# A change to a kernel

A Trainium2 kernel in raw Bass. Each change is traced through the code before it is run; then its result is given, and at the end why.

## The inputs

From the reference program:

~~~python
D_MODEL = 1024
BATCH = 1
SEQ = 1024
DEPTH = 1
MEM_LEN = 256
EPS = 1e-6
CONV_WIDTH = 3
A_WIDTH = D_MODEL // 2
HEAD_DIM = 64
ATTN_WIDTH = D_MODEL // 2
N_Q_HEADS = ATTN_WIDTH // HEAD_DIM
N_KV_HEADS = N_Q_HEADS // 4
KV_WIDTH = N_KV_HEADS * HEAD_DIM
WINDOW = 128
BLOCK = 128
ROPE_THETA = 500000.0
ROT_DIM = HEAD_DIM // 4
MEM_HEADS = 4
MEM_HEAD_DIM = D_MODEL // 8
MEM_WIDTH = MEM_HEADS * MEM_HEAD_DIM
N_BRANCHES = 3
IN_SIZES = (A_WIDTH, A_WIDTH, A_WIDTH, A_WIDTH,
            ATTN_WIDTH, KV_WIDTH, KV_WIDTH, ATTN_WIDTH,
            MEM_WIDTH, MEM_WIDTH,
            N_BRANCHES * D_MODEL)
IN_WIDTH = sum(IN_SIZES)
kernel_name = "hybrid_gated_conv_swa_memxattn_block"
_drawn_inputs = setup_inputs
def setup_inputs(seed: int = 0) -> dict:
    key = jax.random.key(seed)
    ks = jax.random.split(key, 14)
    f32 = jnp.float32
    nrm = lambda k, shape, fan_in: jax.random.normal(k, shape, f32) * (fan_in ** -0.5)
    gain = lambda k, shape: 1.0 + 0.05 * jax.random.normal(k, shape, f32)
    return {
        "x": jax.random.normal(ks[0], (BATCH, SEQ, D_MODEL), f32),
        "mem": jax.random.normal(ks[1], (BATCH, MEM_LEN, D_MODEL), f32),
        "g_pre": gain(ks[2], (DEPTH, D_MODEL)),
        "w_in": nrm(ks[3], (DEPTH, D_MODEL, IN_WIDTH), D_MODEL),
        "w_conv": nrm(ks[4], (DEPTH, CONV_WIDTH, A_WIDTH), CONV_WIDTH),
        "attn_sink": 0.5 * jax.random.normal(ks[5], (DEPTH, N_Q_HEADS), f32),
        "g_mem": gain(ks[6], (DEPTH, D_MODEL)),
        "w_mem_kv": nrm(ks[7], (DEPTH, D_MODEL, 2 * MEM_WIDTH), D_MODEL),
        "w_up_a": nrm(ks[8], (DEPTH, A_WIDTH, D_MODEL), A_WIDTH),
        "w_up_b": nrm(ks[9], (DEPTH, ATTN_WIDTH, D_MODEL), ATTN_WIDTH),
        "w_up_m": nrm(ks[10], (DEPTH, MEM_WIDTH, D_MODEL), MEM_WIDTH),
        "w_out": nrm(ks[11], (DEPTH, D_MODEL, D_MODEL), D_MODEL),
        "g_post": gain(ks[12], (DEPTH, D_MODEL)),
    }
def setup_inputs(seed=0):
    import zlib
    import numpy as np
    out = dict(_drawn_inputs(seed))
    spreads = {}
    factors = {'attn_sink': 64.0, 'g_mem': 8.0, 'w_up_b': 5.012}
    for name, (base, spread) in spreads.items():
        noise = np.random.default_rng([zlib.crc32(name.encode()), seed]).standard_normal(out[name].shape)
        drawn = base * np.exp(spread * noise) if base else spread * noise
        out[name] = __import__('jax').numpy.asarray(drawn.astype(out[name].dtype))
    for name, factor in factors.items():
        out[name] = (out[name] * factor).astype(out[name].dtype)
    return out
~~~

## The kernel

This version passes the check below. Parts that the changes do not touch are left out, as marked.

~~~python
from contextlib import ExitStack, contextmanager
import numpy as np
import concourse.bass as bass
from concourse import mybir
P = 128
D = 1024
SEQ = 1024
KC = D // P
NB = SEQ // P
HALF = 512
AW = D // 2
AC = AW // P
HEAD = 64
GROUP = 4
HEADS = 8
MEM = 256
MHEADS = 4
WIN = 3 * P
EPS = 1e-6
ROPE_THETA = 500000.0
ROT = HEAD // 4
F32 = mybir.dt.float32
F32R = mybir.dt.float32r
ALU = mybir.AluOpType
ACT = mybir.ActivationFunctionType
AX = mybir.AxisListType
T_QKV = 0
T_CONV = T_QKV + 2 + AC
T_MA = T_CONV + 4 * AC
T_ZB = T_MA + 2 * KC
T_MQ = T_ZB + AC
T_MEM = T_MQ + AC
T_MB = T_MEM + 2 * MHEADS
T_ZM = T_MB + 2 * KC
T_MM = T_ZM + AC
T_OUT = T_MM + 2 * KC
Q0, K0, V0, QZ0, P0, PT0, VW0, SIG0, AREA_A = 0, 4096, 5120, 6144, 7168, 8704, 10240, 11008, 12288
MK0, MV0, MX0, MNH0, MNL0 = 4096, 5120, 6144, 8192, 10240
MP0, MPT0, MPH0, MQZ0 = 6144, 7168, 8192, 9216
GP0, TO0 = 8192, 9216
QRAW0, SWAP0, COS0, SIN0, ROT0, VT0 = 0, 1024, 2048, 3072, 4096, 5120
CU0, CS0, TA0 = 2048, 6144, 7168
def await_count(eng, sem, count):
    if not (isinstance(count, int) and count == 0):
        eng.wait_ge(sem, count)
class Chain:
    def __init__(self, eng, sem):
        self.eng, self.sem, self.base, self.inside, self.turn = eng, sem, 0, 0, None
    def link(self, ins):
        self.inside += 1
        ins.then_inc(self.sem, 1)
        at = self.base + self.inside
        if self.turn is not None:
            i, first, per = self.turn
            at = (i - first) * per + at if first else i * per + at
        self.eng.wait_ge(self.sem, at)
    @contextmanager
    def loop(self, first, end, per):
        self.base, self.inside = self.base + self.inside, 0
        with self.eng.Fori(first, end) as i:
            self.turn = (i, first, per)
            yield i
        assert self.inside == per, (self.inside, per)
        self.base, self.inside, self.turn = self.base + per * (end - first), 0, None
def hybrid_layer(nc, x, mem, w8, wup, wmem, wout, g_pre, g_mem, g_post, w_conv, sink,
                 cos, sin, mask, ident_in, out):
    ctx = ExitStack()
    with ctx:
        def sb(name, shape, dt=F32):
            return ctx.enter_context(nc.sbuf_tensor(name, shape, dt))
        def psum(name, shape):
            return ctx.enter_context(nc.psum_tensor(name, shape, F32))
        def sem(name):
            return ctx.enter_context(nc.semaphore(name))
        h_hi = sb("h_hi", [P, KC, SEQ], F32R)
        h_lo = sb("h_lo", [P, KC, SEQ], F32R)
        y_hi = sb("y_hi", [P, AC, SEQ], F32R)
        y_lo = sb("y_lo", [P, AC, SEQ], F32R)
        area_m = sb("area_m", [P, KC * SEQ])
        raw = sb("raw", [P, 2, D])
        w_hi = sb("w_hi", [P, 2, D], F32R)
        w_lo = sb("w_lo", [P, 2, D], F32R)
        with nc.sbuf_tensor("area_a", [P, AREA_A], F32) as area_a:
            pass
        area_r = sb("area_r", [P, AREA_A], F32R)
        maskb = sb("maskb", [P, 5 * P])
        ident = sb("ident", [P, P])
        gpre = sb("gpre", [P, KC])
        gmem = sb("gmem", [P, KC])
        wconv = sb("wconv", [P, 3, AC])
        sinkb = sb("sinkb", [P, HEADS])
        st = sb("st", [P, 12, 8])
        merged = area_m[:, :].rearrange("p (k s) -> p k s", k=KC)
        qT = area_a[:, Q0:K0].rearrange("p (c s) -> p c s", c=AC)
        kT = area_a[:, K0:K0 + SEQ]
        vtok = area_a[:, V0:V0 + SEQ].rearrange("p (b d) -> p b d", b=NB)
        qz = area_a[:, QZ0:QZ0 + 2 * GROUP * P].rearrange("p (g h q) -> p g h q", g=2, h=GROUP)
        probs = area_a[:, P0:P0 + GROUP * WIN].rearrange("p (h k) -> p h k", h=GROUP)
        probsT = area_a[:, PT0:PT0 + 3 * GROUP * P].rearrange("p (j h q) -> p j h q", j=3, h=GROUP)
        vwin = area_a[:, VW0:VW0 + 3 * 2 * P].rearrange("p (j g d) -> p j g d", j=3, g=2)
        sig = area_a[:, SIG0:SIG0 + SEQ]
        conv_c = area_m[:, CS0:CS0 + SEQ]
        conv_cu = area_m[:, CU0:CU0 + SEQ + 2]
        conv_t = area_m[:, TA0:TA0 + SEQ]
        q_raw = area_m[:, QRAW0:QRAW0 + SEQ]
        q_swap = area_m[:, SWAP0:SWAP0 + SEQ]
        cosb = area_m[:, COS0:COS0 + SEQ]
        sinb = area_m[:, SIN0:SIN0 + SEQ]
        rot_t = area_m[:, ROT0:ROT0 + SEQ]
# ... lines 110 to 127 left out
        sa = psum("sa", [P, 3, HALF])
# ... lines 129 to 141 left out
        var_made, root_made, xs_made = sem("var_made"), sem("root_made"), sem("xs_made")
        x_turned, h_hi_made, h_made = sem("x_turned"), sem("h_hi_made"), sem("h_made")
        hi_made, lo_made = sem("hi_made"), sem("lo_made")
        tile_done = sem("tile_done")
        up_half_done = sem("up_half_done")
        drained = [sem(f"drained{p}") for p in range(2)]
        swapped, roped = sem("swapped"), sem("roped")
        v_turned, v_made = sem("v_turned"), sem("v_made")
        sig_made, y_made, y_hi_made, y_ready = sem("sig_made"), sem("y_made"), sem("y_hi_made"), sem("y_ready")
        q_staged, v_staged = sem("q_staged"), sem("v_staged")
        scored, masked, nm_ready, exped = sem("scored"), sem("masked"), sem("nm_ready"), sem("exped")
        p_ready, turned, pt_act, pt_dve = sem("p_ready"), sem("turned"), sem("pt_act"), sem("pt_dve")
        pv_done, o_taken = sem("pv_done"), sem("o_taken")
        memx_ready, mem_turned, mn_made = sem("memx_ready"), sem("mem_turned"), sem("mn_made")
        mq_staged, mscored, mnm_ready, mexped = sem("mq_staged"), sem("mscored"), sem("mnm_ready"), sem("mexped")
        mp_ready, mturned, merged_done = sem("mp_ready"), sem("mturned"), sem("merged_done")
        wo_hi_made, wo_lo_made = sem("wo_hi_made"), sem("wo_lo_made")
        mb_hi_made, mb_lo_made = sem("mb_hi_made"), sem("mb_lo_made")
        out_half_done = sem("out_half_done")
# ... lines 161 to 164 left out
        def _(sp):
            for b in range(NB):
                sp.dma_start(area_m[:, b * D:(b + 1) * D], x[b * P:(b + 1) * P, :]).then_inc(x_landed[b], 16)
                if b == 1:
                    sp.dma_start(ident[:, :], ident_in).then_inc(ident_landed, 16)
# ... lines 170 to 182 left out
            def merge_loads(sp, i, t0, w8_0, up0):
                sp.wait_ge(lo_made, 2 * i + (t0 - 1))
                sp.dma_start(raw[:, 0, :], w8[i + w8_0]).then_inc(raw_landed[0], 16)
                sp.wait_ge(lo_made, 2 * i + t0)
                sp.dma_start(raw[:, 1, 0:AW], wup[i + up0]).then_inc(raw_landed[1], 16)
# ... lines 188 to 219 left out
            with sp.Fori(0, NB // 2 - 1) as i:
                for p in range(2):
                    sp.wait_ge(out_ready, 2 * i + (p + 1))
                    sp.dma_start(out[bass.ds((2 * i + p) * P, P), :], tout[:, p, :]).then_inc(stored[p], 16)
                    sp.dma_start(raw[:, p, :], x[bass.ds((2 * i + (p + 2)) * P, P), :]).then_inc(xres_landed[p], 16)
            sp.wait_ge(out_ready, NB - 1)
            sp.dma_start(out[SEQ - 2 * P:SEQ - P, :], tout[:, 0, :]).then_inc(stored[0], 16)
# ... lines 227 to 233 left out
        def _(pool):
            def low_part(p, nth, width=D):
                pool.wait_ge(hi_made, nth)
                nc.gpsimd.tensor_tensor(w_lo[:, p, 0:width], raw[:, p, 0:width], w_hi[:, p, 0:width].bitcast(F32),
                                        ALU.subtract).then_inc(lo_made, 1)
            low_part(0, 1)
            pool.wait_ge(x_turned, 8)
# ... lines 241 to 250 left out
        def _(pe):
            def product(t_half, p, chunks, src_hi, src_lo, nth, first=0, last=None, ready=None):
                last = 2 * chunks if last is None else last
                if first == 0:
                    await_count(pe, drained[p], t_half)
                for step in range(first, last):
                    half, k = divmod(step, chunks)
# ... lines 258 to 269 left out
                    elif k == chunks - 1 and chunks == AC:
                        mm.then_inc(up_half_done, 1)
            def from_h(i, t0, q=0, first=0, last=None, ready=None):
                product((t0 + q) // 2 + i, q % 2, KC, h_hi, h_lo, 2 * i + (t0 + q + 1),
                        first, last, ready)
            def from_y(i, t0, first=0, last=None):
                product(t0 // 2 + i, 1, AC, y_hi, y_lo, 2 * i + (t0 + 2), first, last)
            spare = [sa[:, 0, :], sa[:, 1, :], sa[:, 2, :], pv[:, :]]
            def turn_x(n):
                half, k = divmod(n, KC)
                if k == 0:
                    pe.wait_ge(xs_made, 2 * half + 2)
                if n >= 4:
                    pe.wait_ge(h_made, n - 3)
                for b in range(4):
                    src = area_m[:, (4 * half + b) * D + k * P:(4 * half + b) * D + (k + 1) * P]
                    mm = pe.transpose(spare[n % 4][:, b * P:(b + 1) * P], src, ident[:, :])
                mm.then_inc(x_turned, 1)
            def turn_then_wait(step):
                if step % KC == 0:
                    for n in range(step, step + 4):
                        turn_x(n)
                elif step % KC <= 4:
                    turn_x(step + 3)
                pe.wait_ge(h_made, step + 1)
            pe.wait_ge(ident_landed, 32)
            for q in range(2 + AC):
                p = q % 2
                from_h(0, T_QKV, q, ready=turn_then_wait if q == 0 else None)
                if q == 2:
                    pe.wait_ge(drained[1], 1)
                    for n in range(2):
                        for b in range(4):
                            mm = pe.transpose(sa[:, n, b * P:(b + 1) * P],
                                              vT[:, (4 * n + b) * P:(4 * n + b + 1) * P], ident[:, :])
                        mm.then_inc(v_turned, 1)
            def conv_tile(j, q):
                product(2 * j + (T_CONV + q) // 2, q % 2, KC, h_hi, h_lo, 4 * j + (T_CONV + q + 1))
            with pe.Fori(0, AC - 1) as j:
                for q in range(4):
                    conv_tile(j, q)
            def scores(i, g, window):
                if g == 0:
                    pe.wait_ge(q_staged, i + 1)
                for h in range(GROUP):
                    b = h % 2
                    if h < 2:
                        await_count(pe, pt_dve, 2 * i + g)
                        await_count(pe, pt_act, 4 * i + 2 * g)
                        pe.wait_ge(v_made, 2)
                    else:
                        pe.wait_ge(masked, 8 * i + (4 * g + h - 1))
                    pe.matmul(sa[:, b, 0:WIN], qz[:, g, h, :], window, start=True, stop=True).then_inc(scored, 1)
            def turn_probs(i, g):
                pe.wait_ge(p_ready, 2 * i + (g + 1))
                for j, bank in enumerate((2, 0, 1)):
                    for h in range(GROUP):
                        mm = pe.transpose(sa[:, bank, h * P:(h + 1) * P], probs[:, h, j * P:(j + 1) * P], ident[:, :])
                    mm.then_inc(turned, 1)
            def values(i, g):
                if g == 0:
                    pe.wait_ge(v_staged, i + 1)
                    await_count(pe, o_taken, i)
                for j in range(3):
                    if j == 1:
                        pe.wait_ge(pt_dve, 2 * i + (g + 1))
                    else:
                        pe.wait_ge(pt_act, 4 * i + (2 * g + 1 + j // 2))
                    mm = pe.matmul(pv[:, :], vwin[:, j, g, :], probsT[:, j, :, :].rearrange("p h q -> p (h q)"),
                                   start=(g == 0 and j == 0), stop=(g == 1 and j == 2))
                mm.then_inc(pv_done, 1)
            def merge_a(i, window, first=False):
                if not first:
                    scores(i, 0, window)
                    values(i - 1, 1)
                from_h(i, T_MA, 0, 0, 10)
                turn_probs(i, 0)
                from_h(i, T_MA, 0, 10, 12)
                scores(i, 1, window)
                values(i, 0)
                from_h(i, T_MA, 0, 12)
                if first:
                    pe.wait_ge(y_ready, AC)
                from_y(i, T_MA, 0, 6)
                turn_probs(i, 1)
                from_y(i, T_MA, 6)
            for q in range(3):
                conv_tile(AC - 1, q)
            scores(0, 0, kT[:, 0:WIN])
            conv_tile(AC - 1, 3)
            merge_a(0, kT[:, 0:WIN], first=True)
            with pe.Fori(1, NB - 1) as i:
                merge_a(i, kT[:, bass.ds((i - 1) * P, WIN)])
            merge_a(NB - 1, kT[:, SEQ - WIN:SEQ])
            values(NB - 1, 1)
            with pe.Fori(0, AC // 2) as i:
                for q in range(2):
                    from_h(i, T_ZB, q)
            for q in range(AC):
                from_h(0, T_MQ, q)
                if q == 1:
                    pe.wait_ge(memx_ready, 1)
                    for n in range(4):
# ... lines 373 to 437 left out
            with pe.Fori(0, KC) as i:
                from_h(i, T_MM)
                pe.wait_ge(y_ready, 3 * AC)
                from_y(i, T_MM)
            def out_block(i, p, first=False, last=False):
                b_no = 2 * i + p
                pe.wait_ge(drained[p], T_OUT // 2 + i)
# ... lines 445 to 468 left out
        def _(act):
            def split_next(p, t_half, nth):
                act.wait_ge(raw_landed[p], 16 * t_half + 16)
                nc.scalar.activation(w_hi[:, p, :], raw[:, p, :], ACT.Copy).then_inc(hi_made, 1)
            def after_tile(t0, per, i, p):
                act.wait_ge(tile_done, per * i + (t0 + 1))
                split_next(p, (per // 2) * i + (t0 + 2) // 2, per * i + (t0 + 3))
            act.wait_ge(st_cleared, 1)
            nc.scalar.activation(st[:, 11, 0:1], st[:, 10, 0:1], ACT.Sqrt)
            def high_of_h(n):
                half, k = divmod(n, KC)
                bank = [sa[:, 0, :], sa[:, 1, :], sa[:, 2, :], pv[:, :]][n % 4]
                act.wait_ge(x_turned, n + 1)
                nc.scalar.activation(h_hi[:, k, half * HALF:(half + 1) * HALF], bank, ACT.Identity,
                                     scale=gpre[:, k:k + 1]).then_inc(h_hi_made, 1)
            def square_sum(b):
                act.wait_ge(x_landed[b], 16)
                nc.scalar.activation(area_a[:, b * D:(b + 1) * D], area_m[:, b * D:(b + 1) * D],
                                     ACT.Square, accum_out=st[:, 0, b:b + 1]).then_inc(ssq_act, 1)
            def roots(pair):
                cols = slice(2 * pair, 2 * pair + 2)
                act.wait_ge(var_made, pair + 1)
                nc.scalar.activation(st[:, 2, cols], st[:, 1, cols], ACT.Sqrt).then_inc(root_made, 1)
# ... lines 492 to 511 left out
            for q in range(2 + AC):
# ... lines 513 to 516 left out
                else:
                    n = q if q == 0 else q - 1
                    if n:
                        act.wait_ge(roped, n)
                    else:
                        act.wait_ge(rope_landed, 48)
# ... lines 523 to 527 left out
                                      q_raw[row + half_rot:row + ROT, :]).then_inc(swapped, 16)
                        act.dma_start(q_swap[row + half_rot:row + ROT, :],
                                      q_raw[row:row + half_rot, :]).then_inc(swapped, 16)
                split_next(p, (q + 2) // 2, q + 3)
                if q == 2:
                    for n in range(2):
                        act.wait_ge(v_turned, n + 1)
                        nc.scalar.copy(vtok[:, 4 * n:4 * n + 4, :],
                                       sa[:, n, :].rearrange("p (b d) -> p b d", b=4)).then_inc(v_made, 1)
            def conv_tiles(j):
                act.wait_ge(tile_done, 4 * j + (T_CONV + 1))
                act.wait_ge(drained[1], 2 * j + T_CONV // 2)
                nc.scalar.copy(conv_c, pm[:, 0, :]).then_inc(drained[0], 1)
                split_next(0, 2 * j + (T_CONV + 2) // 2, 4 * j + (T_CONV + 3))
                after_tile(T_CONV + 1, 4, j, 1)
                after_tile(T_CONV + 2, 4, j, 0)
            def conv_z(j):
                act.wait_ge(tile_done, 4 * j + (T_CONV + 4))
                act.wait_ge(drained[1], 2 * j + (T_CONV // 2 + 1))
                nc.scalar.activation(sig, pm[:, 1, :], ACT.Sigmoid).then_inc(sig_made, 1)
                split_next(1, 2 * j + (T_CONV + 5) // 2, 4 * j + (T_CONV + 6))
                act.wait_ge(y_made, j + 1)
                nc.scalar.activation(y_hi[:, j, :], sig, ACT.Copy).then_inc(y_hi_made, 1)
            with act.Fori(0, AC - 1) as j:
                conv_tiles(j)
                conv_z(j)
            def exps(i, g):
                act.wait_ge(nm_ready, 2 * i + (g + 1))
                nc.scalar.activation(st[:, 4, 4:8], st[:, 4, 0:4], ACT.Exp)
                for h in range(GROUP):
                    ins = nc.scalar.activation(probs[:, h, :], probs[:, h, :], ACT.Exp,
                                               bias=st[:, 3, h:h + 1], accum_out=st[:, 5, h:h + 1])
                ins.then_inc(exped, 1)
            def take_probs(i, g):
                await_count(act, pv_done, 2 * i + g)
                for n, (j, bank) in enumerate(((0, 2), (2, 1))):
                    act.wait_ge(turned, 6 * i + (3 * g + j + 1))
                    nc.scalar.copy(probsT[:, j, :, :],
                                   sa[:, bank, :].rearrange("p (h q) -> p h q", h=GROUP)).then_inc(pt_act, 1)
            def merge_a(i):
                take_probs(i, 0)
                exps(i, 1)
                act.wait_ge(tile_done, 2 * i + (T_MA + 1))
                act.wait_ge(drained[1], i + T_MA // 2)
                nc.scalar.activation(sig, pm[:, 0, :], ACT.Sigmoid).then_inc(drained[0], 1)
                split_next(0, i + (T_MA + 2) // 2, 2 * i + (T_MA + 3))
                take_probs(i, 1)
                act.wait_ge(tile_done, 2 * i + (T_MA + 2))
                split_next(1, i + (T_MA + 2) // 2, 2 * i + (T_MA + 4))
            conv_tiles(AC - 1)
            exps(0, 0)
            conv_z(AC - 1)
            act.wait_ge(y_ready, AC)
            merge_a(0)
            with act.Fori(1, NB) as i:
                exps(i, 0)
                merge_a(i)
            def gated(i, q, t0, n0):
                p = q
                act.wait_ge(tile_done, 2 * i + (t0 + q + 1))
                act.wait_ge(y_ready, 2 * i + (n0 + q))
                nc.scalar.activation(sig, pm[:, p, :], ACT.Sigmoid).then_inc(sig_made, 1)
                split_next(p, i + (t0 + q + 2) // 2, 2 * i + (t0 + q + 3))
                act.wait_ge(y_made, 2 * i + (n0 + q + 1))
                nc.scalar.activation(y_hi[:, 2 * i + q, :], sig, ACT.Copy).then_inc(y_hi_made, 1)
            act.wait_ge(drained[1], T_ZB // 2)
            with act.Fori(0, AC // 2) as i:
                for q in range(2):
                    gated(i, q, T_ZB, AC)
# ... lines 597 to 609 left out
            with act.Fori(0, KC) as i:
                act.wait_ge(mnm_ready, i + 1)
                for h in range(MHEADS):
                    ins = nc.scalar.activation(mprobs[:, h, :], sa[:, h // 2, (h % 2) * MEM:(h % 2 + 1) * MEM],
                                               ACT.Exp, bias=st[:, 3, h:h + 1], scale=float(P) ** -0.5,
                                               accum_out=st[:, 5, h:h + 1])
                ins.then_inc(mexped, 1)
                act.wait_ge(tile_done, 2 * i + (T_MB + 1))
                nc.scalar.activation(sig, pm[:, 0, :], ACT.Sigmoid).then_inc(drained[0], 1)
# ... lines 619 to 621 left out
                nc.scalar.copy(mprobsT[:, 0, :, :],
                               sa[:, 0, :].rearrange("p (h q) -> p h q", h=MHEADS)).then_inc(pt_act, 1)
                act.wait_ge(tile_done, 2 * i + (T_MB + 2))
                split_next(1, i + (T_MB + 2) // 2, 2 * i + (T_MB + 4))
            act.wait_ge(merged_done, KC)
            with act.Fori(0, AC // 2) as i:
                for q in range(2):
                    gated(i, q, T_ZM, 2 * AC)
            def gate_m(i, more):
                act.wait_ge(tile_done, 2 * i + (T_MM + 1))
                act.wait_ge(merged_done, i + KC)
                nc.scalar.activation(sig, pm[:, 0, :], ACT.Sigmoid).then_inc(drained[0], 1)
                if more:
                    split_next(0, i + (T_MM + 2) // 2, 2 * i + (T_MM + 3))
                    act.wait_ge(tile_done, 2 * i + (T_MM + 2))
                    split_next(1, i + (T_MM + 2) // 2, 2 * i + (T_MM + 4))
# ... lines 638 to 641 left out
            def wout_high(steps):
                for n in steps:
                    act.wait_ge(wout_landed[n // KC], 16)
                    nc.scalar.activation(wo_hi[:, n * HALF:(n + 1) * HALF], wout_raw[:, n * HALF:(n + 1) * HALF],
                                         ACT.Copy).then_inc(wo_hi_made, 1)
            def merged_high(p, at, k0=0, k1=KC):
                dst = mb_hi[:, (p * KC + k0) * P:(p * KC + k1) * P].rearrange("p (k q) -> p k q", k=k1 - k0)
                nc.scalar.activation(dst, merged[:, k0:k1, at], ACT.Copy).then_inc(mb_hi_made, 1)
            merged_high(0, slice(0, P), 0, KC - 1)
            wout_high(range(2))
# ... lines 652 to 655 left out
            merged_high(1, slice(P, 2 * P))
            def out_block(i, p, more, last=False):
                if last:
                    act.wait_ge(out_half_done, 1)
# ... lines 660 to 680 left out
        def _(dve):
            chain = Chain(dve, dve_chain)
            link = chain.link
            def inv_root(var, root, r, t):
                link(nc.vector.reciprocal(r, root))
                link(nc.vector.tensor_tensor(t, r, r, ALU.mult))
                link(nc.vector.tensor_tensor(t, t, var, ALU.mult))
                link(nc.vector.tensor_scalar(t, t, -0.5, 1.5, ALU.mult, ALU.add))
                link(nc.vector.tensor_tensor(r, r, t, ALU.mult))
            nc.vector.memset(st[:, :, :], 0.0).then_inc(st_cleared, 1)
            dve.wait_ge(st_cleared, 1)
            def scale_pair(pair):
                cols = slice(2 * pair, 2 * pair + 2)
                dve.wait_ge(ssq_act, 2 * pair + 2)
                nc.vector.tensor_scalar(st[:, 1, cols], st[:, 0, cols], 1.0 / D, EPS, ALU.mult,
                                        ALU.add).then_inc(var_made, 1)
                dve.wait_ge(var_made, pair + 1)
                dve.wait_ge(root_made, pair + 1)
                inv_root(st[:, 1, cols], st[:, 2, cols], st[:, 9, cols], st[:, 10, cols])
                for b in range(2 * pair, 2 * pair + 2):
                    ins = nc.vector.tensor_scalar(area_m[:, b * D:(b + 1) * D], area_m[:, b * D:(b + 1) * D],
                                                  st[:, 9, b:b + 1], None, ALU.mult)
                ins.then_inc(xs_made, 1)
            scale_pair(0)
            scale_pair(1)
            dve.wait_ge(ident_landed, 32)
            for n in range(2 * KC):
# ... lines 708 to 715 left out
                nc.vector.scalar_tensor_tensor(out=h_lo[:, k, cols], in0=bank, scalar=gpre[:, k:k + 1],
                                               in1=h_hi[:, k, cols].bitcast(F32), op0=ALU.mult,
                                               op1=ALU.subtract).then_inc(h_made, 1)
            dve.wait_ge(rope_landed, 48)
            for n in range(1 + AC):
                dst = kT if n == 0 else qT[:, n - 1, :]
                dve.wait_ge(drained[0 if n == 0 else (n + 1) % 2], 1 if n == 0 else (n + 1) // 2 + 1)
                link(nc.vector.tensor_tensor(dst, q_raw, cosb, ALU.mult))
                dve.wait_ge(swapped, 64 * (n + 1))
                link(nc.vector.tensor_tensor(rot_t, q_swap, sinb, ALU.mult))
                nc.vector.tensor_tensor(dst, dst, rot_t, ALU.add).then_inc(roped, 1)
            dve.wait_ge(small_landed, 64)
            nc.vector.memset(conv_cu[:, 0:1], 0.0)
            link(nc.vector.memset(conv_cu[:, SEQ + 1:SEQ + 2], 0.0))
            def tap_weight(j, tap):
                return wconv[:, tap, j:j + 1] if isinstance(j, int) else wconv[:, tap, bass.ds(j, 1)]
            def conv_tiles(j):
                dve.wait_ge(tile_done, 4 * j + (T_CONV + 2))
                dve.wait_ge(drained[0], 2 * j + (T_CONV // 2 + 1))
                nc.vector.tensor_tensor(conv_cu[:, 1:SEQ + 1], pm[:, 1, :], conv_c, ALU.mult).then_inc(drained[1], 1)
                dve.wait_ge(drained[1], 2 * j + (T_CONV // 2 + 1))
                link(nc.vector.tensor_scalar(conv_t, conv_cu[:, 0:SEQ], tap_weight(j, 0), None, ALU.mult))
                for tap in (1, 2):
                    link(nc.vector.scalar_tensor_tensor(out=conv_t, in0=conv_cu[:, tap:tap + SEQ],
                                                        scalar=tap_weight(j, tap), in1=conv_t,
                                                        op0=ALU.mult, op1=ALU.add))
                dve.wait_ge(tile_done, 4 * j + (T_CONV + 3))
                nc.vector.tensor_tensor(conv_t, pm[:, 0, :], conv_t, ALU.mult).then_inc(drained[0], 1)
            def conv_z(j):
                dve.wait_ge(sig_made, j + 1)
                dve.wait_ge(drained[0], 2 * j + (T_CONV // 2 + 2))
                nc.vector.tensor_tensor(sig, pm[:, 1, :], sig, ALU.mult).then_inc(drained[1], 1)
                dve.wait_ge(drained[1], 2 * j + (T_CONV // 2 + 2))
                nc.vector.tensor_tensor(sig, conv_t, sig, ALU.mult).then_inc(y_made, 1)
                dve.wait_ge(y_hi_made, j + 1)
                nc.vector.tensor_tensor(y_lo[:, j, :], sig, y_hi[:, j, :].bitcast(F32),
                                        ALU.subtract).then_inc(y_ready, 1)
                dve.wait_ge(y_ready, j + 1)
            with chain.loop(0, AC - 1, 3) as j:
                conv_tiles(j)
                conv_z(j)
            nc.vector.memset(qz[HEAD:P, 0, :, :], 0.0)
            nc.vector.memset(qz[0:HEAD, 1, :, :], 0.0)
            nc.vector.memset(vwin[:, :, 0, HEAD:P], 0.0)
            link(nc.vector.memset(vwin[:, :, 1, 0:HEAD], 0.0))
            def stage_q(at):
                link(nc.vector.tensor_copy(qz[0:HEAD, 0, :, :], qT[0:HEAD, :, at]))
                nc.vector.tensor_copy(qz[HEAD:P, 1, :, :], qT[HEAD:P, :, at]).then_inc(q_staged, 1)
            def softmax_head(i, g, mask_at):
                for h in range(GROUP):
                    dve.wait_ge(scored, 8 * i + (4 * g + h + 1))
                    nc.vector.memset(st[:, 11, GROUP * g + h:GROUP * g + h + 1], 0.0)
                    nc.vector.tensor_tensor_reduce(
                        out=probs[:, h, :], in0=sa[:, h % 2, 0:WIN], in1=maskb[:, mask_at:mask_at + WIN],
                        scale=float(HEAD) ** -0.5, scalar=-3.0e38, op0=ALU.add, op1=ALU.max,
                        accum_out=st[:, 0, h:h + 1]).then_inc(masked, 1)
                dve.wait_ge(masked, 8 * i + (4 * g + 4))
                sinks = sinkb[:, GROUP * g:GROUP * g + GROUP]
                link(nc.vector.tensor_tensor(st[:, 1, 0:4], st[:, 0, 0:4], sinks, ALU.max))
                link(nc.vector.tensor_scalar(st[:, 3, 0:4], st[:, 1, 0:4], -1.0, None, ALU.mult))
                nc.vector.tensor_tensor(st[:, 4, 0:4], sinks, st[:, 3, 0:4], ALU.add).then_inc(nm_ready, 1)
            def softmax_tail(i, g):
                dve.wait_ge(exped, 2 * i + (g + 1))
                link(nc.vector.tensor_tensor(st[:, 5, 4:8], st[:, 5, 0:4], st[:, 4, 4:8], ALU.add))
                link(nc.vector.reciprocal(st[:, 6, 0:4], st[:, 5, 4:8]))
                for h in range(GROUP):
                    ins = nc.vector.tensor_scalar(probs[:, h, :], probs[:, h, :], st[:, 6, h:h + 1], None, ALU.mult)
                ins.then_inc(p_ready, 1)
            def take_probs(i, g):
                dve.wait_ge(turned, 6 * i + (3 * g + 2))
                await_count(dve, pv_done, 2 * i + g)
                nc.vector.tensor_copy(probsT[:, 1, :, :],
                                      sa[:, 0, :].rearrange("p (h q) -> p h q", h=GROUP)).then_inc(pt_dve, 1)
            def take_output(i, at):
                dve.wait_ge(pv_done, 2 * i + 2)
                nc.vector.tensor_copy(qT[:, :, at], pv[:, :].rearrange("p (c q) -> p c q", c=AC)).then_inc(o_taken, 1)
            def merge_a(i, window, mask_at, before, after):
                if before is not None:
                    take_output(i - 1, before)
                link(nc.vector.tensor_copy(vwin[:, :, 0, 0:HEAD], vtok[:, window, 0:HEAD]))
                nc.vector.tensor_copy(vwin[:, :, 1, HEAD:P], vtok[:, window, HEAD:P]).then_inc(v_staged, 1)
                softmax_tail(i, 0)
                take_probs(i, 0)
                softmax_head(i, 1, mask_at)
                softmax_tail(i, 1)
                if after is not None:
                    stage_q(after)
                take_probs(i, 1)
            def gate_up_a(i):
                dve.wait_ge(tile_done, 2 * i + (T_MA + 2))
                dve.wait_ge(drained[0], i + (T_MA // 2 + 1))
                at = i if isinstance(i, int) else bass.ds(i, 1)
                nc.vector.tensor_tensor(merged[:, at, :], sig, pm[:, 1, :], ALU.mult).then_inc(drained[1], 1)
            LINKS_A = 10
            dve.wait_ge(v_made, 2)
            stage_q(slice(0, P))
            conv_tiles(AC - 1)
            softmax_head(0, 0, 2 * P)
            conv_z(AC - 1)
            merge_a(0, slice(0, 3), 2 * P, None, slice(P, 2 * P))
            with chain.loop(1, NB - 1, LINKS_A) as i:
                softmax_head(i, 0, P)
                gate_up_a(i - 1)
                merge_a(i, bass.ds(i - 1, 3), P, bass.ds((i - 1) * P, P), bass.ds((i + 1) * P, P))
            softmax_head(NB - 1, 0, 0)
            gate_up_a(NB - 2)
            merge_a(NB - 1, slice(NB - 3, NB), 0, slice((NB - 2) * P, (NB - 1) * P), None)
            take_output(NB - 1, slice((NB - 1) * P, SEQ))
            gate_up_a(NB - 1)
            dve.wait_ge(o_taken, NB)
            def gated(i, q, t0, n0):
                p = q
                dve.wait_ge(sig_made, 2 * i + (n0 + q + 1))
                nc.vector.tensor_tensor(sig, pm[:, p, :], sig, ALU.mult).then_inc(drained[p], 1)
                dve.wait_ge(drained[p], i + ((t0 + q) // 2 + 1))
                at = bass.ds(2 * i + q, 1)
                nc.vector.tensor_tensor(sig, qT[:, at, :], sig, ALU.mult).then_inc(y_made, 1)
                dve.wait_ge(y_hi_made, 2 * i + (n0 + q + 1))
                nc.vector.tensor_tensor(y_lo[:, at, :], sig, y_hi[:, at, :].bitcast(F32),
                                        ALU.subtract).then_inc(y_ready, 1)
                dve.wait_ge(y_ready, 2 * i + (n0 + q + 1))
            with dve.Fori(0, AC // 2) as i:
# ... lines 838 to 848 left out
            for b in range(2):
                ins = nc.vector.tensor_scalar(memx[:, b, :], memx[:, b, :], st[:, 9, b:b + 1], None, ALU.mult)
            ins.then_inc(memx_ready, 1)
            def take_mq(q):
                dve.wait_ge(tile_done, T_MQ + q + 1)
                nc.vector.tensor_copy(qT[:, q, :], pm[:, q % 2, :]).then_inc(drained[q % 2], 1)
            take_mq(0)
            take_mq(1)
            for n in range(4):
                dve.wait_ge(mem_turned, n + 1)
                bank = [sa[:, 0, :], sa[:, 1, :], sa[:, 2, :], pv[:, :]][n]
                for kk in range(2):
                    k, part = 2 * n + kk, bank[:, kk * MEM:(kk + 1) * MEM]
                    link(nc.vector.tensor_scalar(mn_hi[:, k, :], part, gmem[:, k:k + 1], None, ALU.mult))
                    ins = nc.vector.scalar_tensor_tensor(out=mn_lo[:, k, :], in0=part, scalar=gmem[:, k:k + 1],
                                                         in1=mn_hi[:, k, :].bitcast(F32), op0=ALU.mult,
                                                         op1=ALU.subtract)
                ins.then_inc(mn_made, 1)
            def memory_low(n):
                width = AW if n == T_MB + 1 - T_MEM else D
                dve.wait_ge(lo_made, T_MEM + n)
                dve.wait_ge(hi_made, T_MEM + n + 1)
                nc.vector.tensor_tensor(w_lo[:, n % 2, 0:width], raw[:, n % 2, 0:width],
                                        w_hi[:, n % 2, 0:width].bitcast(F32), ALU.subtract).then_inc(lo_made, 1)
            take_mq(2)
            memory_low(0)
# ... lines 875 to 879 left out
            dve.wait_ge(tile_done, T_MB)
            def stage_mq(at):
                nc.vector.tensor_copy(mqz, qT[:, :, at]).then_inc(mq_staged, 1)
            def merge_in(i, t0, n0):
                dve.wait_ge(tile_done, 2 * i + (t0 + 2))
                dve.wait_ge(drained[0], i + (t0 // 2 + 1))
                nc.vector.tensor_tensor(sig, sig, pm[:, 1, :], ALU.mult).then_inc(drained[1], 1)
                dve.wait_ge(drained[1], i + (t0 // 2 + 1))
                at = i if isinstance(i, int) else bass.ds(i, 1)
                nc.vector.tensor_tensor(merged[:, at, :], merged[:, at, :], sig, ALU.add).then_inc(merged_done, 1)
            def merge_b(i, here, after):
                for b in range(2):
                    dve.wait_ge(mscored, 2 * i + (b + 1))
# ... lines 893 to 900 left out
                for h in range(MHEADS):
                    ins = nc.vector.tensor_scalar(mprobs[:, h, :], mprobs[:, h, :], st[:, 6, h:h + 1], None, ALU.mult)
                ins.then_inc(mp_ready, 1)
                dve.wait_ge(mturned, 2 * i + 2)
                dve.wait_ge(pv_done, i + 2 * NB)
                nc.vector.tensor_copy(mprobsT[:, 1, :, :],
                                      sa[:, 1, :].rearrange("p (h q) -> p h q", h=MHEADS)).then_inc(pt_dve, 1)
                merge_in(i, T_MB, 0)
                dve.wait_ge(pv_done, i + (2 * NB + 1))
                nc.vector.tensor_copy(qT[:, :, here], pv[:, :].rearrange("p (h q) -> p h q", h=MHEADS)).then_inc(o_taken, 1)
            LINKS_B = 3
            stage_mq(slice(0, P))
# ... lines 913 to 923 left out
            def wout_low(steps):
                for n in steps:
                    dve.wait_ge(wo_hi_made, n + 1)
                    nc.vector.tensor_tensor(wo_lo[:, n * HALF:(n + 1) * HALF], wout_raw[:, n * HALF:(n + 1) * HALF],
                                            wo_hi[:, n * HALF:(n + 1) * HALF].bitcast(F32),
                                            ALU.subtract).then_inc(wo_lo_made, 1)
            def merged_low(p, at, nth, k0=0, k1=KC):
                cols = slice((p * KC + k0) * P, (p * KC + k1) * P)
                dve.wait_ge(mb_hi_made, nth)
                nc.vector.tensor_tensor(mb_lo[:, cols].rearrange("p (k q) -> p k q", k=k1 - k0), merged[:, k0:k1, at],
                                        mb_hi[:, cols].bitcast(F32).rearrange("p (k q) -> p k q", k=k1 - k0),
                                        ALU.subtract).then_inc(mb_lo_made, 1)
            def last_merge(half):
                cols = slice(half * HALF, (half + 1) * HALF)
                if half == 0:
                    dve.wait_ge(up_half_done, 3 * KC)
                    link(nc.vector.tensor_tensor(sig[:, cols], sig[:, cols], pm[:, 1, cols], ALU.mult))
                else:
                    dve.wait_ge(tile_done, T_OUT)
                    nc.vector.tensor_tensor(sig[:, cols], sig[:, cols], pm[:, 1, cols], ALU.mult).then_inc(drained[1], 1)
                    dve.wait_ge(drained[1], T_OUT // 2)
                nc.vector.tensor_tensor(merged[:, KC - 1, cols], merged[:, KC - 1, cols], sig[:, cols],
                                        ALU.add).then_inc(merged_done, 1)
# ... lines 947 to 955 left out
            dve.wait_ge(gpost_landed, 16)
            def out_block(i, p, more, last=False):
                halves = [slice(0, HALF), slice(HALF, D)] if last else [slice(0, D)]
                def times_g(cols):
                    return nc.vector.tensor_tensor(tout[:, p, cols], pm[:, p, cols], gpostb[:, cols], ALU.mult)
                await_count(dve, stored[p], 16 * i)
                var, root, r, t = (st[:, n, p:p + 1] for n in (7, 8, 9, 10))
                total = st[:, 6, p:p + 1]
# ... lines 964 to 989 left out
def _units(np_, w, order):
    rows = w.shape[0]
    u = w.reshape(rows // P, P, w.shape[1] // P, P)[:, :, order, :]
    return np_.ascontiguousarray(u.transpose(2, 1, 0, 3)).reshape(len(order), P, rows)
# ... lines 994 to 1006 left out
    return cos, sin, strip, np.eye(P, dtype=np.float32)
def kernel(x, mem, g_pre, w_in, w_conv, attn_sink, g_mem, w_mem_kv, w_up_a, w_up_b, w_up_m, w_out, g_post):
# ... lines 1009 to 1030 left out
    def columns(g):
        return np.ascontiguousarray(np.asarray(g)[0].reshape(-1, P).T)
# ... lines 1033 to 1041 left out
    ins = [nc.dram_tensor(f"in_{n}", a.shape, F32, kind="ExternalInput").ap() for n, a in arrays.items()]
    out = nc.dram_tensor("out_0", (SEQ, D), F32, kind="ExternalOutput").ap()
# ... lines 1044 to 1047 left out
~~~

## The check

Each version is built for the chip and then run in the instruction-level simulator with its race detector on. The run must end, and the outputs must be finite and agree with the reference within bounds. A version can fail by a data race, a semaphore race, a deadlock, NaN or inf, wrong values, a read of memory that it has not written, or a refusal by the build. The simulator fills memory that was never written with NaN and refuses most reads of bytes that still belong to an earlier tile.

## Change 1, to the kernel above

~~~diff
--- before.py
+++ after.py
@@ -34,12 +34,13 @@
 T_ZM = T_MB + 2 * KC
 T_MM = T_ZM + AC
 T_OUT = T_MM + 2 * KC
-Q0, K0, V0, QZ0, P0, PT0, VW0, SIG0, AREA_A = 0, 4096, 5120, 6144, 7168, 8704, 10240, 11008, 12288
+Q0, K0, V0, QZ0, P0, PT0, VW0, SIG0, KH0, AREA_A = 0, 4096, 5120, 6144, 7168, 8704, 10240, 11008, 12032, 13056
 MK0, MV0, MX0, MNH0, MNL0 = 4096, 5120, 6144, 8192, 10240
 MP0, MPT0, MPH0, MQZ0 = 6144, 7168, 8192, 9216
 GP0, TO0 = 8192, 9216
 QRAW0, SWAP0, COS0, SIN0, ROT0, VT0 = 0, 1024, 2048, 3072, 4096, 5120
-CU0, CS0, TA0 = 2048, 6144, 7168
+CU0, TA0, CS0 = 2048, 4096, 5120
+QL0, KW0, KH1 = 6144, 6656, 7168
 def await_count(eng, sem, count):
     if not (isinstance(count, int) and count == 0):
         eng.wait_ge(sem, count)
@@ -76,13 +77,15 @@
         h_lo = sb("h_lo", [P, KC, SEQ], F32R)
         y_hi = sb("y_hi", [P, AC, SEQ], F32R)
         y_lo = sb("y_lo", [P, AC, SEQ], F32R)
-        area_m = sb("area_m", [P, KC * SEQ])
+        def two_names(name, shape):
+            with nc.sbuf_tensor(name, shape, F32) as as_f32:
+                pass
+            return as_f32, sb(name + "_r", shape, F32R)
+        area_m, area_mr = two_names("area_m", [P, KC * SEQ])
         raw = sb("raw", [P, 2, D])
         w_hi = sb("w_hi", [P, 2, D], F32R)
         w_lo = sb("w_lo", [P, 2, D], F32R)
-        with nc.sbuf_tensor("area_a", [P, AREA_A], F32) as area_a:
-            pass
-        area_r = sb("area_r", [P, AREA_A], F32R)
+        area_a, area_r = two_names("area_a", [P, AREA_A])
         maskb = sb("maskb", [P, 5 * P])
         ident = sb("ident", [P, P])
         gpre = sb("gpre", [P, KC])
@@ -94,7 +97,13 @@
         qT = area_a[:, Q0:K0].rearrange("p (c s) -> p c s", c=AC)
         kT = area_a[:, K0:K0 + SEQ]
         vtok = area_a[:, V0:V0 + SEQ].rearrange("p (b d) -> p b d", b=NB)
-        qz = area_a[:, QZ0:QZ0 + 2 * GROUP * P].rearrange("p (g h q) -> p g h q", g=2, h=GROUP)
+        q_stack = area_r[:, QZ0:QZ0 + 2 * GROUP * P].rearrange("p (g h q) -> p g h q", g=2, h=GROUP)
+        q_stack_f32 = area_a[:, QZ0:QZ0 + 2 * GROUP * P].rearrange("p (g h q) -> p g h q", g=2, h=GROUP)
+        q_low = area_m[:, QL0:QL0 + GROUP * P].rearrange("p (h q) -> p h q", h=GROUP)
+        k_hi = [area_r[:, KH0:KH0 + SEQ], area_mr[:, KH1:KH1 + SEQ]]
+        k_hi_f32 = [area_a[:, KH0:KH0 + SEQ], area_m[:, KH1:KH1 + SEQ]]
+        k_lo = area_r[:, K0:K0 + SEQ]
+        k_lo_window = area_mr[:, KW0:KW0 + WIN]
         probs = area_a[:, P0:P0 + GROUP * WIN].rearrange("p (h k) -> p h k", h=GROUP)
         probsT = area_a[:, PT0:PT0 + 3 * GROUP * P].rearrange("p (j h q) -> p j h q", j=3, h=GROUP)
         vwin = area_a[:, VW0:VW0 + 3 * 2 * P].rearrange("p (j g d) -> p j g d", j=3, g=2)
@@ -148,6 +157,8 @@
         swapped, roped = sem("swapped"), sem("roped")
         v_turned, v_made = sem("v_turned"), sem("v_made")
         sig_made, y_made, y_hi_made, y_ready = sem("sig_made"), sem("y_made"), sem("y_hi_made"), sem("y_ready")
+        k_split, k_doubled = sem("k_split"), sem("k_doubled")
+        q_moved = sem("q_moved")
         q_staged, v_staged = sem("q_staged"), sem("v_staged")
         scored, masked, nm_ready, exped = sem("scored"), sem("masked"), sem("nm_ready"), sem("exped")
         p_ready, turned, pt_act, pt_dve = sem("p_ready"), sem("turned"), sem("pt_act"), sem("pt_dve")
@@ -310,7 +321,9 @@
                     conv_tile(j, q)
             def scores(i, g, window):
                 if g == 0:
-                    pe.wait_ge(q_staged, i + 1)
+                    pe.wait_ge(q_moved, 32 * i + 32)
+                own = slice(g * HEAD, (g + 1) * HEAD)
+                low = k_lo[own, window] if isinstance(window, slice) else k_lo_window[own, :]
                 for h in range(GROUP):
                     b = h % 2
                     if h < 2:
@@ -319,7 +332,9 @@
                         pe.wait_ge(v_made, 2)
                     else:
                         pe.wait_ge(masked, 8 * i + (4 * g + h - 1))
-                    pe.matmul(sa[:, b, 0:WIN], qz[:, g, h, :], window, start=True, stop=True).then_inc(scored, 1)
+                    pe.matmul(sa[:, b, 0:WIN], q_stack[:, g, h, :], k_hi[g][:, window], start=True, stop=False)
+                    pe.matmul(sa[:, b, 0:WIN], q_stack[own, g, h, :], low,
+                              start=False, stop=True).then_inc(scored, 1)
             def turn_probs(i, g):
                 pe.wait_ge(p_ready, 2 * i + (g + 1))
                 for j, bank in enumerate((2, 0, 1)):
@@ -355,12 +370,13 @@
                 from_y(i, T_MA, 6)
             for q in range(3):
                 conv_tile(AC - 1, q)
-            scores(0, 0, kT[:, 0:WIN])
+            pe.wait_ge(k_doubled, 32)
+            scores(0, 0, slice(0, WIN))
             conv_tile(AC - 1, 3)
-            merge_a(0, kT[:, 0:WIN], first=True)
+            merge_a(0, slice(0, WIN), first=True)
             with pe.Fori(1, NB - 1) as i:
-                merge_a(i, kT[:, bass.ds((i - 1) * P, WIN)])
-            merge_a(NB - 1, kT[:, SEQ - WIN:SEQ])
+                merge_a(i, bass.ds((i - 1) * P, WIN))
+            merge_a(NB - 1, slice(SEQ - WIN, SEQ))
             values(NB - 1, 1)
             with pe.Fori(0, AC // 2) as i:
                 for q in range(2):
@@ -534,6 +550,10 @@
                         act.wait_ge(v_turned, n + 1)
                         nc.scalar.copy(vtok[:, 4 * n:4 * n + 4, :],
                                        sa[:, n, :].rearrange("p (b d) -> p b d", b=4)).then_inc(v_made, 1)
+                    act.wait_ge(k_split, 1)
+                    for g in range(2):
+                        own, other = slice(g * HEAD, (g + 1) * HEAD), slice((1 - g) * HEAD, (2 - g) * HEAD)
+                        act.dma_start(k_hi_f32[g][other, :], k_hi_f32[g][own, :]).then_inc(k_doubled, 16)
             def conv_tiles(j):
                 act.wait_ge(tile_done, 4 * j + (T_CONV + 1))
                 act.wait_ge(drained[1], 2 * j + T_CONV // 2)
@@ -564,24 +584,34 @@
                     act.wait_ge(turned, 6 * i + (3 * g + j + 1))
                     nc.scalar.copy(probsT[:, j, :, :],
                                    sa[:, bank, :].rearrange("p (h q) -> p h q", h=GROUP)).then_inc(pt_act, 1)
-            def merge_a(i):
+            def move_q(i):
+                act.wait_ge(q_staged, i + 1)
+                for g in range(2):
+                    own, other = slice(g * HEAD, (g + 1) * HEAD), slice((1 - g) * HEAD, (2 - g) * HEAD)
+                    act.dma_start(q_stack_f32[other, g, :, :], q_low[own, :, :]).then_inc(q_moved, 16)
+            def merge_a(i, more=True):
                 take_probs(i, 0)
                 exps(i, 1)
                 act.wait_ge(tile_done, 2 * i + (T_MA + 1))
                 act.wait_ge(drained[1], i + T_MA // 2)
                 nc.scalar.activation(sig, pm[:, 0, :], ACT.Sigmoid).then_inc(drained[0], 1)
                 split_next(0, i + (T_MA + 2) // 2, 2 * i + (T_MA + 3))
+                if more:
+                    move_q(i + 1)
                 take_probs(i, 1)
                 act.wait_ge(tile_done, 2 * i + (T_MA + 2))
                 split_next(1, i + (T_MA + 2) // 2, 2 * i + (T_MA + 4))
+            move_q(0)
             conv_tiles(AC - 1)
             exps(0, 0)
             conv_z(AC - 1)
             act.wait_ge(y_ready, AC)
             merge_a(0)
-            with act.Fori(1, NB) as i:
+            with act.Fori(1, NB - 1) as i:
                 exps(i, 0)
                 merge_a(i)
+            exps(NB - 1, 0)
+            merge_a(NB - 1, more=False)
             def gated(i, q, t0, n0):
                 p = q
                 act.wait_ge(tile_done, 2 * i + (t0 + q + 1))
@@ -724,6 +754,14 @@
                 dve.wait_ge(swapped, 64 * (n + 1))
                 link(nc.vector.tensor_tensor(rot_t, q_swap, sinb, ALU.mult))
                 nc.vector.tensor_tensor(dst, dst, rot_t, ALU.add).then_inc(roped, 1)
+                if n == 0:
+                    dve.wait_ge(roped, 1)
+                    for g in range(2):
+                        own = slice(g * HEAD, (g + 1) * HEAD)
+                        link(nc.vector.tensor_copy(k_hi[g][own, :], kT[own, :]))
+                        ins = nc.vector.tensor_tensor(k_lo[own, :], kT[own, :], k_hi_f32[g][own, :], ALU.subtract)
+                    ins.then_inc(k_split, 1)
+            dve.wait_ge(roped, 1 + AC)
             dve.wait_ge(small_landed, 64)
             nc.vector.memset(conv_cu[:, 0:1], 0.0)
             link(nc.vector.memset(conv_cu[:, SEQ + 1:SEQ + 2], 0.0))
@@ -754,13 +792,20 @@
             with chain.loop(0, AC - 1, 3) as j:
                 conv_tiles(j)
                 conv_z(j)
-            nc.vector.memset(qz[HEAD:P, 0, :, :], 0.0)
-            nc.vector.memset(qz[0:HEAD, 1, :, :], 0.0)
             nc.vector.memset(vwin[:, :, 0, HEAD:P], 0.0)
             link(nc.vector.memset(vwin[:, :, 1, 0:HEAD], 0.0))
-            def stage_q(at):
-                link(nc.vector.tensor_copy(qz[0:HEAD, 0, :, :], qT[0:HEAD, :, at]))
-                nc.vector.tensor_copy(qz[HEAD:P, 1, :, :], qT[HEAD:P, :, at]).then_inc(q_staged, 1)
+            def stage_q(i, at, window=None):
+                await_count(dve, q_moved, 32 * i)
+                own = [slice(g * HEAD, (g + 1) * HEAD) for g in range(2)]
+                if window is not None:
+                    nc.vector.tensor_copy(k_lo_window, kT[:, window])
+                for g in range(2):
+                    ins = nc.vector.tensor_copy(q_stack[own[g], g, :, :], qT[own[g], :, at])
+                link(ins)
+                for g in range(2):
+                    ins = nc.vector.tensor_tensor(q_low[own[g], :, :], qT[own[g], :, at],
+                                                  q_stack_f32[own[g], g, :, :], ALU.subtract)
+                ins.then_inc(q_staged, 1)
             def softmax_head(i, g, mask_at):
                 for h in range(GROUP):
                     dve.wait_ge(scored, 8 * i + (4 * g + h + 1))
@@ -789,7 +834,7 @@
             def take_output(i, at):
                 dve.wait_ge(pv_done, 2 * i + 2)
                 nc.vector.tensor_copy(qT[:, :, at], pv[:, :].rearrange("p (c q) -> p c q", c=AC)).then_inc(o_taken, 1)
-            def merge_a(i, window, mask_at, before, after):
+            def merge_a(i, window, mask_at, before, after, after_window=None):
                 if before is not None:
                     take_output(i - 1, before)
                 link(nc.vector.tensor_copy(vwin[:, :, 0, 0:HEAD], vtok[:, window, 0:HEAD]))
@@ -799,7 +844,7 @@
                 softmax_head(i, 1, mask_at)
                 softmax_tail(i, 1)
                 if after is not None:
-                    stage_q(after)
+                    stage_q(i + 1, after, after_window)
                 take_probs(i, 1)
             def gate_up_a(i):
                 dve.wait_ge(tile_done, 2 * i + (T_MA + 2))
@@ -808,15 +853,19 @@
                 nc.vector.tensor_tensor(merged[:, at, :], sig, pm[:, 1, :], ALU.mult).then_inc(drained[1], 1)
             LINKS_A = 10
             dve.wait_ge(v_made, 2)
-            stage_q(slice(0, P))
+            stage_q(0, slice(0, P))
             conv_tiles(AC - 1)
             softmax_head(0, 0, 2 * P)
             conv_z(AC - 1)
-            merge_a(0, slice(0, 3), 2 * P, None, slice(P, 2 * P))
-            with chain.loop(1, NB - 1, LINKS_A) as i:
+            merge_a(0, slice(0, 3), 2 * P, None, slice(P, 2 * P), slice(0, WIN))
+            with chain.loop(1, NB - 2, LINKS_A) as i:
                 softmax_head(i, 0, P)
                 gate_up_a(i - 1)
-                merge_a(i, bass.ds(i - 1, 3), P, bass.ds((i - 1) * P, P), bass.ds((i + 1) * P, P))
+                merge_a(i, bass.ds(i - 1, 3), P, bass.ds((i - 1) * P, P), bass.ds((i + 1) * P, P),
+                        bass.ds(i * P, WIN))
+            softmax_head(NB - 2, 0, P)
+            gate_up_a(NB - 3)
+            merge_a(NB - 2, slice(NB - 3, NB), P, slice((NB - 3) * P, (NB - 2) * P), slice((NB - 1) * P, SEQ))
             softmax_head(NB - 1, 0, 0)
             gate_up_a(NB - 2)
             merge_a(NB - 1, slice(NB - 3, NB), 0, slice((NB - 2) * P, (NB - 1) * P), None)
~~~

### Trace

1. Hunks in order.
 - Constants: KH0=12032, AREA_A 12288→13056. In area_m, TA0 moves 7168→4096, CS0 moves 6144→5120, and QL0=6144, KW0=6656, KH1=7168 are new.
 - `two_names`: area_m and area_a each get an F32 name and an F32R name.
 - Views: `qz` becomes `q_stack` (F32R) and `q_stack_f32`; `q_low`, `k_hi`, `k_lo` (on kT's bytes) and `k_lo_window` are new.
 - Semaphores: k_split, k_doubled, q_moved.
 - PE: scores wait on q_moved and use two F32R matmuls per head; windows become slices.
 - ACT: two K DMAs at q==2, `move_q`, last trip peeled.
 - DVE: K split in the rope loop, a wait for roped 5, a new `stage_q`, zero memsets gone, trip NB-2 peeled.

2. Space in bytes per partition. h_hi, h_lo and area_m take 98304; y_hi and y_lo 32768; raw, w_hi and w_lo 24576; area_r 13056·4 = 52224. Together that is 207872. maskb 2560, ident 512, gpre 32, gmem 32, wconv 48, sinkb 32 and st 384 bring it to 211472. The Trainium skill's SBUF page gives about 208 KiB usable, which leaves about 1,300. Lines 110 to 127 are left out; a further large tensor there would matter. The printed sum fits.

3. Do the two names share bytes? `two_names` opens the F32 tensor, leaves its context, then allocates the same shape, exactly as area_a/area_r were allocated. Nothing is allocated between.

4. Overlaps in area_m. TA0 4096..5120 is rot_t's range. The last read of rot_t is the add of n=4, which increments roped to 5; `dve.wait_ge(roped, 1 + AC)` stands before the first conv write. CS0 5120..6144 is vT's range. PE reads vT at q==2, and ACT waits v_turned 1 and 2 before any conv tile. conv_cu covers 2048..3074, the old cos/sin range, whose reads are linked. q_low 6144..6656, the window 6656..7040 and k_hi[1] 7168..8192 are disjoint from one another and from conv.

5. Was x still needed at 7168..8192 when k_hi[1] is written? The loop over 2*KC on DVE comes first and needs all transposes; h_made is complete on DVE's own queue. ACT's square reads were awaited through ssq_act. Free.

6. K split. `dve.wait_ge(roped, 1)`, then for g=0 rows 0..63 and g=1 rows 64..127: a linked copy into k_hi as F32R, then k_lo = kT − k_hi in place, same elements. k_split rises on the last subtract; DVE is strict FIFO, and the first subtract is followed by a linked copy whose completion is awaited. ACT then issues two DMAs, own rows to other rows, 16 each; PE waits k_doubled 32, the full total. Both sides are F32, so no cast falls on HWDGE.

7. Could ACT hang on k_split at q==2? DVE n=0 needs swapped 64, issued at ACT's q==0, and rope_landed. None depends on ACT beyond q==2. No cycle.

8. Arithmetic of scores. For g=0 the first matmul contracts 128 rows: rows 0..63 q_hi·k_hi, rows 64..127 q_low·k_hi (doubled). The second contracts own rows, q_hi·k_lo. The sum omits only low·low. For g=1 the halves swap: q_low[64:128] moves to rows 0..63, k_hi[1][64:128] is copied to 0..63. The removed zeros are no longer wanted, because every row now has data. Start=True clears bank b and start=False adds in the same columns. Both operands of the second matmul start at partition 0 or 64, a permitted row position; 384 columns fit one bank.

9. The two matmuls write one bank from a 128-row and a 64-row tile. Is that a row-tile collision? The TensorE page says MATMULs start and complete in program order. The PSUM page's measured collision is between different row tiles of one tiling mode; this pair shares rows, and is not that measured case. It remains a small risk.

10. F32R operands. k_hi own, k_lo, k_lo_window and q_hi are written under F32R names. The other rows of k_hi are bit copies of rounded values. The other rows of q_stack come from q_low, an F32 result never rounded to F32R, moved under the F32 name. Any rounding at the matmul touches only bits far below q_hi, so values hold. A builder rule about rounded producers would see the F32R names written only by F32R outputs. The Trainium skill does not say more.

11. q_moved counts. stage_q(0): no wait. move_q(0) waits q_staged 1, adds 32; scores(0,0) wait 32. In merge_a(0), stage_q(1) waits q_moved 32, so q_low's earlier reads have ended; move_q(1) waits q_staged 2, PE waits 64. At i=3: stage_q(4) waits 128, PE waits 160. Last: stage_q(7) waits 224, move_q(7) waits q_staged 8, PE waits 256. Each wait covers both DMAs in flight, and the next pair cannot start until it is met.

12. Overwrites of q_stack and k_lo_window in stage_q(i+1): `softmax_head(i, 1)` has waited scored 8i+8, the last second-matmul of block i. The DMA to q_stack's other rows follows q_staged, hence follows the same point.

13. Windows. PE's loop i=1..6 reads k_lo_window; block 0 and block 7 pass plain slices and read k_lo directly. DVE stages slice(0, WIN) in merge_a(0) for i=1; its loop 1..5 stages i·P for blocks 2..6; merge_a(6) stages none, and none is needed. The order window copy → q_staged → ACT → q_moved → PE holds.

14. merged overwrites. gate_up_a(6) writes 6144..7168 after softmax_head(7,0), which waits for scored 60; PE had q_moved 256 by then, and block 6's window reads ended. scores(7,1) reads k_lo, q_stack and k_hi[1] only, none in that range. gate_up_a(7) writes 7168..8192 after take_output(7), past scored 64. Blocks 0..5 write below 6144, where conv is finished.

15. Chain count per trip: softmax_head 2, vwin 1, tail 2, head 2, tail 2, stage_q 1, total 10 = LINKS_A. The peeled trip 6 and the rope additions use the running base. Unlinked copies before `link(ins)` complete first in FIFO order.

16. Deadlock in merge_a. ACT stops in move_q(i+1) until DVE has passed softmax_tail(i,1), whose exps(i,1) ACT already issued; scores(i,1) need pt_act 4i+2, from take_probs(i,0), also earlier. ACT's move_q(0) precedes conv_tiles(3), but stage_q(0) needs only v_made and the finished conv loop. Trips: ACT 0..6 plus 7 with more=False gives moves 1..7, matching q_staged 8.

17. KH0 12032..13056 begins where sig ends (11008+1024). mn_lo reaches 12288, but its writes come after all attention blocks.

18. Weighed: no ordering, count or value fault appears. The riskiest new access is the q_low reuse with DMA in flight, closed by `await_count(dve, q_moved, 32 * i)`. Remaining doubt lies in the margin of about 1,300 bytes and F32R or row-tile build rules. The forecast is a pass.

Verdict before the run: it passes the check (chance of passing: 80 in 100).

### Result

The version read memory that it had not written, or went out of bounds.

~~~text
RuntimeError: Attempt to read data for sbuf tensor area_a (id: 15) accessed memory that's potentially conflicting with
  - area_a_r (line 71, 
~~~

## Trying a fix

The message reports a read through `area_a` (id 15) that meets bytes of `area_a_r`, the F32R name from `two_names`; its line 71 belongs to `area_a_r` and is likely its allocation. The first such read is in the K split: `k_hi[0]` is written through `area_r`, then the subtraction reads `k_hi_f32[0]` through `area_a`. Shared addresses do not make the two names one tensor in the simulator's record of what was written. The change repeats the slip: in `k_hi_f32[1]`, in `q_stack_f32`, in both DMA destinations that PE reads as F32R, and in `kT[:, window]`, read after `k_lo` overwrote K0. The repair must keep each value's writer and readers under one name. Bitcasting the F32R views at their definitions mends every split-view use at once; the window copy must read `k_lo`.

~~~diff
--- before.py
+++ after.py
@@ -99,8 +99,8 @@
         vtok = area_a[:, V0:V0 + SEQ].rearrange("p (b d) -> p b d", b=NB)
         q_stack = area_r[:, QZ0:QZ0 + 2 * GROUP * P].rearrange("p (g h q) -> p g h q", g=2, h=GROUP)
-        q_stack_f32 = area_a[:, QZ0:QZ0 + 2 * GROUP * P].rearrange("p (g h q) -> p g h q", g=2, h=GROUP)
+        q_stack_f32 = q_stack.bitcast(F32)
         q_low = area_m[:, QL0:QL0 + GROUP * P].rearrange("p (h q) -> p h q", h=GROUP)
         k_hi = [area_r[:, KH0:KH0 + SEQ], area_mr[:, KH1:KH1 + SEQ]]
-        k_hi_f32 = [area_a[:, KH0:KH0 + SEQ], area_m[:, KH1:KH1 + SEQ]]
+        k_hi_f32 = [k.bitcast(F32) for k in k_hi]
         k_lo = area_r[:, K0:K0 + SEQ]
         k_lo_window = area_mr[:, KW0:KW0 + WIN]
@@ -799,5 +799,5 @@
                 own = [slice(g * HEAD, (g + 1) * HEAD) for g in range(2)]
                 if window is not None:
-                    nc.vector.tensor_copy(k_lo_window, kT[:, window])
+                    nc.vector.tensor_copy(k_lo_window, k_lo[:, window].bitcast(F32))
                 for g in range(2):
                     ins = nc.vector.tensor_copy(q_stack[own[g], g, :, :], qT[own[g], :, at])
~~~

Every read of K high, K low and the query stack now uses the name that its writer used, while dtypes seen by the DMAs stay F32. Addresses, semaphore counts, links and space do not move. Two risks remain: the build may object to F32 DMA writes into a tensor allocated as F32R, and the in-place `k_lo` subtraction needs the record to separate rows 0 to 63 from rows 64 to 127. A pass is somewhat more likely than not. Chance of passing: 66 in 100.

The patched version passed the check.

The run confirms the cause and both forecast risks stayed away: the F32 DMA writes into F32R tensors built, and the in-place `k_lo` subtraction was accepted. The patched version was not run on a chip. Addresses, data and order are as before, so the patch only quiets the check. It gives up no overlap and no part of the change. No run tested the three changed lines singly.

## Why change 1 failed

The deciding rule comes from the check: most reads are refused where the bytes still belong to another tensor, whatever the order. Before the change the printed lines kept to it: `kT` and `qz` were written and read under `area_a`, `area_m` had one name, and F32R parts were read back through a `bitcast` of their own tensor.

By the code, the bytes were written and `link` waits for the copy before the subtract, so the patch cures no hardware fault. Only the checker objects.

The trace in hindsight. Step 3 asked "Do the two names share bytes?" and stopped at yes, comparing the new pair with `area_a`/`area_r`. It never asked under which name the bytes were written before each read. Step 6 checked the order and the F32 dtype of the K split, but not the tensors behind `k_hi[g]` and `k_hi_f32[g]`, whose definitions showed the fault.

Step 10 came closest, noting rows moved "under the F32 name". It then looked only for a rounding rule, and spoke of F32R names "written only by F32R outputs", although the values that the DMAs bring to the other rows of `q_stack` and `k_hi` were written under F32 names. Steps 12 and 13 cleared the window on order and ranges alone and missed that `kT[:, window]` reads what `k_lo` wrote. Step 18 then placed the remaining doubt only in the space margin and in the F32R or row-tile build rules, and so forecast a pass; the fault lay in the reads across the two names.

The printed code already reads F32R data as `y_hi[:, j, :].bitcast(F32)` and `mn_hi[:, k, :].bitcast(F32)`, the form that the patched version uses. The sums of steps 2, 11 and 15 recount correctly.

To carry over. When a change lays two named tensors over the same bytes, list for each read the name that last wrote those bytes; under this simulator most reads through the other name fail even when order and data are right, while a `bitcast` of the owning tensor passed.
